# A change to a kernel

A Trainium2 kernel in Tile. Each change is traced through the code before it is run; then its result is given, and at the end why.

## The inputs

From the reference program:

~~~python
D_MODEL = 1024
BATCH = 1
SEQ = 512
DEPTH = 1
HEAD_DIM = 64
N_DIFF_HEADS = (D_MODEL // 2) // (2 * HEAD_DIM)
N_DIL_HEADS = (D_MODEL // 2) // HEAD_DIM
DIFF_WIDTH = N_DIFF_HEADS * 2 * HEAD_DIM
DIL_WIDTH = N_DIL_HEADS * HEAD_DIM
MIX_WIDTH = DIFF_WIDTH + DIL_WIDTH
D_FF = 256 * ((8 * D_MODEL // 3 + 255) // 256)
DILATED_CONFIGS = ((128, 1), (512, 4), (2048, 16))
NUM_BUCKETS = 32
MAX_DISTANCE = 2048
N_BIAS_COLS = 2 * N_DIFF_HEADS + N_DIL_HEADS
Q_BLOCK = 128
EPS = 1e-6
kernel_name = 'hybrid_diffattn_dilated_macaron'
_drawn_inputs = setup_inputs
def setup_inputs(seed: int = 0) -> dict:
    key = jax.random.key(seed)
    ks = jax.random.split(key, 20)
    f32 = jnp.float32
    nrm = lambda k, shape, scale: jax.random.normal(k, shape, f32) * scale
    gain = lambda k, shape: 1.0 + 0.05 * jax.random.normal(k, shape, f32)
    return {
        'x': jax.random.normal(ks[0], (BATCH, SEQ, D_MODEL), f32),
        'ffn1_norm': gain(ks[1], (DEPTH, D_MODEL)),
        'ffn1_w_gate': nrm(ks[2], (DEPTH, D_MODEL, D_FF), D_MODEL ** -0.5),
        'ffn1_w_up': nrm(ks[3], (DEPTH, D_MODEL, D_FF), D_MODEL ** -0.5),
        'ffn1_w_down': nrm(ks[4], (DEPTH, D_FF, D_MODEL), D_FF ** -0.5),
        'mix_norm': gain(ks[5], (DEPTH, D_MODEL)),
        'w_in': nrm(ks[6], (DEPTH, D_MODEL, 3 * MIX_WIDTH), D_MODEL ** -0.5),
        'lambda_q1': nrm(ks[7], (DEPTH, HEAD_DIM), 0.1),
        'lambda_k1': nrm(ks[8], (DEPTH, HEAD_DIM), 0.1),
        'lambda_q2': nrm(ks[9], (DEPTH, HEAD_DIM), 0.1),
        'lambda_k2': nrm(ks[10], (DEPTH, HEAD_DIM), 0.1),
        'subln_gain': gain(ks[11], (DEPTH, 2 * HEAD_DIM)),
        'w_out': nrm(ks[12], (DEPTH, MIX_WIDTH, D_MODEL), MIX_WIDTH ** -0.5),
        'ffn2_norm': gain(ks[13], (DEPTH, D_MODEL)),
        'ffn2_w_gate': nrm(ks[14], (DEPTH, D_MODEL, D_FF), D_MODEL ** -0.5),
        'ffn2_w_up': nrm(ks[15], (DEPTH, D_MODEL, D_FF), D_MODEL ** -0.5),
        'ffn2_w_down': nrm(ks[16], (DEPTH, D_FF, D_MODEL), D_FF ** -0.5),
        'rel_bias': nrm(ks[17], (NUM_BUCKETS, N_BIAS_COLS), 0.3),
        'final_norm': gain(ks[18], (D_MODEL,)),
    }
def setup_inputs(seed=0):
    import zlib
    import numpy as np
    out = dict(_drawn_inputs(seed))
    spreads = {}
    factors = {'lambda_k1': 25.056,
     'lambda_q2': 27.944,
     'lambda_k2': 42.028,
     'ffn2_norm': 3.125,
     'lambda_q1': 8.0,
     'mix_norm': 3.91}
    for name, (base, spread) in spreads.items():
        noise = np.random.default_rng([zlib.crc32(name.encode()), seed]).standard_normal(out[name].shape)
        drawn = base * np.exp(spread * noise) if base else spread * noise
        out[name] = __import__('jax').numpy.asarray(drawn.astype(out[name].dtype))
    for name, factor in factors.items():
        out[name] = (out[name] * factor).astype(out[name].dtype)
    return out
~~~

## The kernel

This version passes the check below. Parts that the changes do not touch are left out, as marked.

~~~python
import heapq
import math
from contextlib import ExitStack
import numpy as np
import concourse.bacc as _bacc
import concourse.bass as bass
import concourse.tile as _tile
from concourse import mybir
from concourse._compat import with_exitstack
from concourse.bass_utils import run_bass_kernel_spmd as _run
from concourse.masks import make_identity
F32 = mybir.dt.float32
# ... lines 13 to 17 left out
P = 128
S = 512
D = 1024
FF = 2816
KD = D // P
JF = FF // P
HD = 64
NQ = S // P
EPS = 1e-6
LAM0 = 0.8 - 0.6 * math.exp(-0.3 * 0)
NB = 32
MAXD = 2048
RL = 640
BIG = 1.0e30
LAM_MAX = 1.0e30
WARM = 7
DIRECT = (0, 7)
EARLY = (5, 3)
PAIRED = (6, 4)
PLAIN = 6
SEVEN = (("a11", "w", "b11"), ("s3", "z", "t3"), ("s2", "x", "t2"), ("a12", "w", "b21"),
         ("s1", "y", "t1"), ("a22", "x", "t4"), ("s4", "y", "b22"))
LAST_SEVEN = SEVEN[:4] + (SEVEN[5], SEVEN[4], SEVEN[6])
# ... lines 41 to 46 stand in the diff
PLACE = 1024 + 64
F32_MAX = 3.4028234e38
# ... lines 49 to 54 stand in the diff
    nc = tc.nc
    V, A, G, T = nc.vector, nc.scalar, nc.gpsimd, nc.tensor
    ctx.enter_context(tc.manual_schedule(engines={mybir.EngineType.PE}))
    cp = ctx.enter_context(tc.tile_pool(name="cp", bufs=1))
    sl = ctx.enter_context(tc.tile_pool(name="sl", bufs=1))
    tp = ctx.enter_context(tc.tile_pool(name="tp", bufs=2))
    wp = ctx.enter_context(tc.tile_pool(name="wp", bufs=3))
    sp = ctx.enter_context(tc.tile_pool(name="sp", bufs=4))
    pp = ctx.enter_context(tc.tile_pool(name="pp", bufs=4, space=PSUM))
    dp = ctx.enter_context(tc.tile_pool(name="dp", bufs=1, space=DRAM))
    def slot(i, nm, dt=F32):
        return sl.tile([P, S], dt, tag=f"slot{i}", name=nm)
    def mm_bank(nm):
        return pp.tile([P, S], F32, tag="mm", name=nm, bufs=4)
    cp.tile([P, 96], F32, tag="pad", name="pad")
    xh = [cp.tile([P, S], F32R, tag=f"xh{k}", name=f"xh{k}") for k in range(KD)]
    xl = [cp.tile([P, S], F32R, tag=f"xl{k}", name=f"xl{k}") for k in range(KD)]
# ... lines 72 to 74 left out
    x = [None] + [cp.tile([P, S], F32, tag=f"x{k}", name=f"x{k}")[:] for k in range(1, KD)]
    x0 = sp.tile([P, S + 4 * KD + 1], F32, tag="x0", name="x0", bufs=1)
    sm = x0[:, S:]
    x[0] = x0[:, :S]
    w_all = wp.tile([P, 6 * PLACE], F32R, tag="w", name="w", bufs=1)
# ... lines 80 to 84 left out
    def load_w(src, nm, n=1024, shift=0):
        raw = wp.tile([P, 1024], F32, tag="raw", name=f"raw_{nm}")
        nc.sync.dma_start(raw[:, :n], src)
        return (raw, *w_place(shift))
    def split_w(raw, h, l, a, b):
        A.copy(h[:, a:b], raw[:, a:b])
        V.tensor_tensor(l[:, a:b], raw[:, a:b], h[:, a:b].bitcast(F32), op=ALU.subtract)
    def get_w(src, nm, n=1024, shift=0):
        raw, h, l = load_w(src, nm, n, shift)
        split_w(raw, h, l, 0, n)
        return h, l
    def mm3(po, wh, wl, mh, ml, first, last, on=False):
        T.matmul(po, wh, mh, start=first, stop=False, skip_group_check=on)
        T.matmul(po, wh, ml, start=False, stop=False, skip_group_check=on)
        T.matmul(po, wl, mh, start=False, stop=last, skip_group_check=on)
    def gain(norm, k):
        return sm[:, norm * KD + k:norm * KD + k + 1]
    def split_x(k, norm, h, l, both=False):
# ... lines 103 to 108 left out
        V.scalar_tensor_tensor(l[:], x[k], g, h[:].bitcast(F32), op0=ALU.mult, op1=ALU.subtract)
    def early_x(nm):
        return ([slot(28 + k, f"eh{nm}{k}", F32R) for k in range(KD)],
                [slot(36 + k, f"el{nm}{k}", F32R) for k in range(KD)])
# ... lines 113 to 118 left out
            G.tensor_tensor(sq[:], sq[:], t[:], op=ALU.add)
    def rsqrt_steps(v, n, nm):
        yi = sp.tile([P, n], I32, tag=f"yi{n}", name=f"yi_{nm}", bufs=2)
        t = sp.tile([P, n], F32, tag=f"yt{n}", name=f"yt_{nm}", bufs=2)
        y = yi[:].bitcast(F32)
        def guess():
            V.tensor_single_scalar(yi[:], v.bitcast(I32), 1, op=ALU.logical_shift_right)
            V.tensor_scalar(yi[:], yi[:], -1.0, float(0x5F3759DF), op0=ALU.mult, op1=ALU.add)
        def newton():
            V.scalar_tensor_tensor(t[:], y, -0.5, y, op0=ALU.mult, op1=ALU.mult)
            V.tensor_tensor(t[:], t[:], v, op=ALU.mult)
            V.scalar_tensor_tensor(y, t[:], 1.5, y, op0=ALU.add, op1=ALU.mult)
        return y, [guess, newton, newton, newton]
    def rsqrt_small(v, n, nm):
        y, steps = rsqrt_steps(v, n, nm)
        for f in steps:
            f()
        return y
    def rstd(nm, res):
        def means():
            ps = pp.tile([P, S], F32, tag="s", name=f"st_{nm}", bufs=2)
            for i in range(NQ):
                T.matmul(ps[:, i:i + 1], sq[:, i * P:(i + 1) * P], ones_d[:, 0:1],
                         start=True, stop=True)
            v = sp.tile([P, NQ], F32, tag="nv", name=f"nv_{nm}", bufs=1)
            V.tensor_scalar_add(v[:], ps[:, :NQ], EPS)
            y = rsqrt_small(v[:], NQ, nm)
            col = res["col"] = sp.tile([P, NQ], F32, tag="rcol", name=f"rcol_{nm}", bufs=1)
            V.tensor_copy(col[:], y)
            dg = res["dg"] = tp.tile([P, S], F32, tag="ptb", name=f"dg_{nm}")
            for i in range(NQ):
                V.tensor_scalar_mul(dg[:, i * P:(i + 1) * P], ident[:], col[:, i:i + 1])
        def spread():
            pb = pp.tile([P, S], F32, tag="s", name=f"bc_{nm}", bufs=2)
            T.matmul(pb[:], ones_m[:], res["dg"][:], start=True, stop=True)
            bc = res["bc"] = cp.tile([P, S], F32, tag="rbc", name=f"rbc_{nm}")
            V.tensor_copy(bc[:], pb[:])
        return means, spread
    def ffn(wgu, wst, wd, wdg, n0, n1, norm, early, res, nm, hooks, ended, first=None,
# ... lines 158 to 169 stand in the diff
                bc = res["bc"]
                V.tensor_tensor(t1[:], pg[:], bc[:], op=ALU.mult)
                A.activation(t1[:], t1[:], AF.Silu)
                t2 = tp.tile([P, S], F32, tag="ob", name=f"t2{nm}{j}")
                V.tensor_tensor(t2[:], pu[:], bc[:], op=ALU.mult)
                V.tensor_tensor(t1[:], t2[:], t1[:], op=ALU.mult)
            else:
                A.activation(t1[:], pg[:], AF.Silu)
                V.tensor_tensor(t1[:], pu[:], t1[:], op=ALU.mult)
            activated(j, t1)
        def normed_x(p):
            for k in (2 * p, 2 * p + 1):
                n = slot(8 + k, f"nx{nm}{k}")
                nx.append(n)
                V.scalar_tensor_tensor(n[:], x[k], gain(norm, k), res["bc"][:],
                                       op0=ALU.mult, op1=ALU.mult)
                A.copy(xh[k][:], n[:])
                V.tensor_tensor(xl[k][:], n[:], xh[k][:].bitcast(F32), op=ALU.subtract)
        def t_places():
            rows = [tp.tile([P, 5 * HS], F32R, tag=f"pr{p % 2}", name=f"tt{nm}{p}")
                    for p in range(4)]
            more = tp.tile([P, 12 * HS], F32R, tag="tx", name=f"tx{nm}", bufs=1)
# ... lines 192 to 232 stand in the diff
        for j in range(PLAIN + 8, JF, 2):
# ... lines 234 to 240 stand in the diff
                ops.append((u, o))
                starts.append(now)
                now += PLAIN_STEP if u[0] == "p" else STEP
        starts.append(now)
        def rows(u):
            if u[0] == "d":
                return wdg[u[1], u[2]], wdg[u[1], u[2] + 1]
            return [wst[u[1] + i - n1][int(u[0] == "u")] for i in range(2)]
# ... lines 249 to 256 stand in the diff
            return PAIR_SLOTS[(u[1] - PLAIN) // 2 % 4][o:o + 2]
        sums, raws, second, made, half, g, hs = {}, {}, {}, {}, [], {}, {}
        def weight_sums(u):
            r0, r1 = rows(u)
            a11, a21, a22 = r0[:, :512], r1[:, :512], r1[:, 512:]
            sums[u] = []
            for i, (a, b) in enumerate(((a21, a22), (a11, a21))):
                t = slot(sum_slots(u)[i], f"s{2 * i + 1}{nm}{'_'.join(map(str, u))}")
# ... lines 265 to 270 stand in the diff
            for a in whole:
                t = wp.tile([P, 1024], F32, tag="raw", name=f"raw{len(raws[u])}{nm}{u[0]}")
                nc.sync.dma_start(t[:, :a.shape[-1]], a)
                raws[u].append(t)
        def source(t):
            u, o = ops[t]
            r0 = raws[u][0]
            if o[0] == "p":
                return r0[:, :PLAIN * P]
            return {"a11": r0[:, :512], "a12": r0[:, 512:], "a22": raws[u][-1][:, :512],
                    "s1": sums[u][0][:], "s3": sums[u][1][:], "s2": second.get(u),
                    "s4": second.get(u)}[o[0]]
        def total(t):
            u, o = ops[t]
            r0 = raws[u][0]
            if o[0] == "s2":
                s2 = second[u] = tp.tile([P, S], F32, tag="ob", name=f"s2{nm}{t}")[:]
                V.tensor_tensor(s2, sums[u][0][:], r0[:, :512], op=ALU.add)
            else:
                V.tensor_tensor(second[u], r0[:, 512:], second[u], op=ALU.add)
        def high(t):
            u, o = ops[t]
# ... lines 293 to 296 left out
            else:
                if not half:
                    h, l = w_place(ODD)
                    half.extend([(h[:, :512], l[:, :512]), (h[:, 512:], l[:, 512:])])
                    if t and ops[t - 1][1][0] == "p":
                        half.pop(0)
                made[t] = half.pop(0)
            A.copy(made[t][0], source(t))
        def low(t):
            h, l = made[t]
            V.tensor_tensor(l, source(t), h.bitcast(F32), op=ALU.subtract)
        def moving(u, block):
            if u[0] == "d":
                return [hs[PLAIN + 8 * u[1] + 2 * p][block] for p in range(4)]
            if block[0] == "b":
                k, c = int(block[1]) - 1, (left, right)[int(block[2]) - 1]
                return [(xh[2 * p + k][:, c], xl[2 * p + k][:, c]) for p in range(4)]
            i = ("t1", "t3", "t4", "t2").index(block)
            c = slice(i * HS, (i + 1) * HS)
            return [(th[p][i] if p == 3 else th[p][:, c], tl[p][:, c]) for p in range(4)]
        events, count = [], [0]
        def at(time, rank, f, *a):
            count[0] += 1
            heapq.heappush(events, (time, rank, count[0], f, a))
        def put(time, f, *a):
            at(time, 0, f, *a)
        def run(until):
            while events and events[0][0] <= until:
                _, _, _, f, a = heapq.heappop(events)
                f(*a)
        def add(o, a, b):
            V.tensor_tensor(o, a, b, op=ALU.add)
        def mul(o, a, b):
            V.tensor_tensor(o, a, b, op=ALU.mult)
        def less(o, a, b):
            V.tensor_tensor(o, a, b, op=ALU.subtract)
        def stt(o, a, f, b, op1):
            V.scalar_tensor_tensor(o, a, f, b, op0=ALU.mult, op1=op1)
        def product(t):
            u, o = ops[t]
            h, l = made.pop(t)
            if o[0] == "p":
                m = u[1]
                po = mm_bank(f"pd{nm}{m}")
                for k in range(PLAIN):
                    c = slice(k * P, (k + 1) * P)
                    mm3(po[:], h[:, c], l[:, c], ah[k][:], al[k][:], k == 0, k == PLAIN - 1)
                put(starts[t + 1], stt, x[m], po[:], 0.5, x[m], ALU.add)
                return
            if t == begin[u]:
                made[u] = {}
                for b, tag in zip("wxyz", bank_tags(u)):
                    made[u][b] = pp.tile([P, S], F32, tag=tag, name=f"p{b}{u[0]}{nm}{t}",
                                         bufs=4 if tag == "mm" else 2)[:, :HS]
            banks = made[u]
            seeded = o[0] not in ("a11", "s3")
            if t == 0 or ops[t - 1][1][0] == "p":
                T.matmul(banks[o[1]][:, :P], h[:, :P], moving(u, o[2])[0][0][:, :P],
                         start=True, stop=False, skip_group_check=True)
            for p, mv in enumerate(moving(u, o[2])):
                c = slice(p * P, (p + 1) * P)
                mm3(banks[o[1]], h[:, c], l[:, c], *mv, not seeded and p == 0, p == 3, seeded)
            if o[0] == "a11":
                at(starts[t + 1], -1, A.copy, banks["x"], banks["w"])
            elif o[0] == "s2":
                at(starts[t + 1], -1, A.copy, banks["y"], banks["x"])
            elif u[0] == "d":
                down_step(starts[t + 1], u, o[0], banks)
            else:
                pair_step(starts[t + 1], u, o[0], banks)
# ... lines 367 to 373 stand in the diff
            p7 = (sq if u[0] == "u" else res["bc"])[:, left]
            def silu(r, c, p, scale=1.0):
# ... lines 376 to 390 stand in the diff
                    put(t, add, res["bc"][:, right], py, p7)
                elif o == "a22":
                    put(t, add, p7, px, p7)
# ... lines 394 to 403 stand in the diff
                    put(t, mul, g0[:, left], pw, g0[:, left])
                elif o == "s1":
                    put(t, add, sq[:, right], py, p7)
                elif o == "a22":
                    put(t, add, sq[:, left], px, p7)
                    put(t, stt, g1[:], sq[:], -1.0, g1[:], ALU.mult)
                elif o == "s4":
                    put(t, mul, g0[:, right], py, g0[:, right])
                    kept(j, t - STEP, t - 3 * STEP, t)
        def kept(j, t1, t0, t2):
            g0, g1 = g[j][0], g[j][1]
            def cast(o, a):
                A.copy(o, a)
            def rest(o, a, h):
                V.tensor_tensor(o, a, h.bitcast(F32), op=ALU.subtract)
            def parts(t, h, l, a):
                put(t, cast, h, a)
                put(t + STEP, rest, l, a, h)
            if j < PLAIN:
                for r, t in ((1, t1), (0, t2)):
                    h = ah[j + r] = slot(j + r, f"ah{nm}{j + r}", F32R)
                    l = al[j + r] = slot(JF + j + r, f"al{nm}{j + r}", F32R)
                    parts(t + STEP, h[:], l[:], g[j][r][:])
                return
            places = [lambda n=n, i=i: slot(i, f"h{n}{nm}{j}", F32R)
                      for n, i in enumerate(PAIR_SLOTS[(j - PLAIN) // 2 % 4])]
            t = {}
            def b11():
                t["b"] = places[0]()
                A.copy(t["b"][:, left], g0[:, left])
            def b2():
                t["h2"] = places[1]()
                A.copy(t["h2"][:], g1[:])
# ... lines 437 to 439 left out
            def t0_parts():
                t["h0"] = places[3]()
                A.copy(t["h0"][:], g0[:])
# ... lines 443 to 445 left out
            def t1_parts():
                t["h1"] = places[5]()
                A.copy(t["h1"][:], g1[:])
            def t1_rest():
                t["l1"] = places[6]()
                rest(t["l1"][:], g1[:], t["h1"][:])
                b = hs[j] = {"b11": (t["b"][:, left], t["b"][:, right])}
                for n, i, c in (("b21", 2, left), ("b22", 2, right), ("t1", 0, left),
                                ("t3", 0, right), ("t4", 1, left), ("t2", 1, right)):
                    b[n] = t[f"h{i}"][:, c], t[f"l{i}"][:, c]
            put(t0 + STEP, b11)
            put(t0 + 2 * STEP, lambda: rest(t["b"][:, right], g0[:, left], t["b"][:, left]))
            put(t1 + STEP, b2)
            n = max(t1, t2)
            put(n, less, g0[:, left], g0[:, left], g0[:, right])
            put(n + STEP, b2_rest)
            put(n + STEP, less, g0[:, right], g1[:, right], g0[:, right])
            at(n + 2 * STEP, 0.5, t0_parts)
            put(n + 2 * STEP, stt, g1[:, right], g1[:, right], -1.0, g0[:, left], ALU.subtract)
            put(n + 2 * STEP, stt, g1[:, left], g1[:, right], -1.0, g1[:, left], ALU.subtract)
            at(n + 3 * STEP, 5, t1_parts)
            late = STEP * (1 + (j > n1))
            at(n + 3 * STEP + late, 1, t0_rest)
            at(n + 4 * STEP + late, 1, t1_rest)
        def down_step(t, u, o, banks):
            _, group, m = u
            pw, px, py, pz = (banks[b] for b in "wxyz")
            p7 = res["bc"][:, left]
            x0_, x1_ = x[m], x[m + 1]
            if o == "s3":
                put(t, A.copy, p7, pz)
                for c in (left, right):
                    put(t + STEP, stt, x1_[:, c], p7, -0.5, x1_[:, c], ALU.add)
            elif o == "a12":
                put(t, stt, x0_[:, left], pw, 0.5, x0_[:, left], ALU.add)
            elif o == "s1":
                put(t, stt, x1_[:, right], py, -0.5, x1_[:, right], ALU.add)
            elif o == "a22":
                put(t, stt, x1_[:, left], px, -0.5, x1_[:, left], ALU.add)
            else:
                put(t, stt, x0_[:, right], py, 0.5, x0_[:, right], ALU.add)
            if last is not None and u == units[-1]:
# ... lines 488 to 494 stand in the diff
                    at(starts[t] - 2 * PLAIN_STEP, 1, load, u)
                    at(starts[t] - 3 * STEP, 3, high, t)
                    at(starts[t] - 2 * STEP, 2.5, low, t)
                else:
                    if t == begin[u]:
                        if u != units[0]:
                            time, s0 = starts[t] - 14 * STEP, sum_slots(u)
                            if s0 in seen:
                                time = max(time, starts[begin[seen[s0]] + 2])
# ... lines 504 to 511 stand in the diff
                        else:
                            at(starts[t] - 5 * STEP, 2, total, t)
                    at(starts[t] - 4 * STEP, 3, high, t)
                    if o[0] == "a11" and t and ops[t - 1][1][0] != "p":
                        at(starts[t] - 2 * STEP, 0.5, low, t)
                    else:
                        at(starts[t] - 3 * STEP, 2.5, low, t)
                at(starts[t], 4, product, t)
# ... lines 520 to 547 stand in the diff
            else:
# ... lines 549 to 555 stand in the diff
                        o = kk * 256 + c * P
                        mm3(pt[:], wh[:, o:o + P], wl[:, o:o + P], mv[0][k][:], mv[1][k][:],
                            k == 0, k == KD - 1)
                    if (j, k) in hooks:
# ... lines 560 to 575 stand in the diff
    G.memset(ones_d[:], 1.0 / D)
    A.copy(one[:], ones_d[:])
    warm = pp.tile([P, S], F32, tag="s", name="warm", bufs=2)
    for i in range(WARM):
        T.matmul(warm[:, :P], ones_m[:], ones_m[:], start=True, stop=True)
    heads = [[mm_bank(f"p{c}a{j}") for c in "gu"] for j in range(2)]
    sqts = {}
    early = early_x("a")
    def add_square(k):
        V.tensor_tensor(sq[:], sq[:], sqts[k][:], op=ALU.add)
    with tc.manual_schedule(engines={mybir.EngineType.DVE, mybir.EngineType.Activation}):
        for t in range(4):
            raw = wp.tile([P, 1024], F32, tag="raw", name=f"raw_f{t}")
            h, l = w_place()
            for kk in range(2):
                k = 2 * t + kk
                if k == 0:
# ... lines 593 to 596 left out
                for c0, c1 in pieces:
                    nc.sync.dma_start(raw[:, c0:c1], wf[t, :, c0:c1])
                split_x(k, 0, early[0][k], early[1][k], k == 0)
                for c0, c1 in pieces:
                    split_w(raw, h, l, c0, c1)
                if k == 0:
                    square_x(0)
                else:
                    sqts[k] = slot(4 + k, f"sqt{k}")
# ... lines 606 to 608 left out
                for j in range(2):
                    for c in range(2):
                        o = kk * 512 + (2 * j + c) * P
                        mm3(heads[j][c][:], h[:, o:o + P], l[:, o:o + P],
                            early[0][k][:], early[1][k][:], k == 0, k == KD - 1)
        add_square(KD - 1)
# ... lines 615 to 626 left out
    def bias_rows():
        oh, rb, ac = bias_in
        bv = tp.tile([P, 1280], F32, tag="pr1", name="bv")[:16, :RL]
        for c0 in (0, 320):
            pb = pp.tile([P, S], F32, tag="s", name=f"pbias{c0}", bufs=2)
            T.matmul(pb[:16, :320], rb, oh[:, c0:c0 + 320], start=True, stop=True)
            V.tensor_tensor(bv[:, c0:c0 + 320], ac[:, c0:c0 + 320], pb[:16, :320],
                            op=ALU.subtract)
        nc.gpsimd.dma_start(dt_[:], bv)
    def strip(h, i):
        b = slot(8 + i, f"strip{h}")
# ... lines 638 to 641 left out
    n1 = {}
    means, spread = rstd("n1", n1)
    means()
    def squared(m, t, put):
        if m == 1:
            put(t + STEP, A.activation, sq[:], x[m], AF.Square)
# ... lines 648 to 650 left out
            sqt[0] = tp.tile([P, S], F32, tag="ptb", name=f"sqd{m}")
            A.activation(sqt[0][:], x[m], AF.Square)
        put(t + STEP, square)
        put(t + 2 * STEP, lambda: V.tensor_tensor(sq[:], sq[:], sqt[0][:], op=ALU.add))
    def to_mixer(m, t, put):
        g = gain(1, m)
        put(t + STEP, lambda: A.activation(xh[m][:], x[m], AF.Copy, scale=g))
        squared(m, t, put)
        put(t + 2 * STEP, lambda: V.scalar_tensor_tensor(xl[m][:], x[m], g, xh[m][:].bitcast(F32),
                                                  op0=ALU.mult, op1=ALU.subtract))
    ffn(wgu1, wst1, wd1, wdg1, EARLY[0], PAIRED[0], 0, early, n1, "a", {(2, 2): spread}, to_mixer,
# ... lines 662 to 665 left out
    V.tensor_tensor(lp, lt[:, 0:2, :], lt[:, 2:4, :], op=ALU.mult)
    ls = sp.tile([P, 2], F32, tag="lme", name="ls", bufs=1)
    V.reduce_sum(ls[:], lp, axis=AX.X)
    A.activation(ls[:], ls[:], AF.Exp)
    V.tensor_tensor(nlam[:], ls[:, 1:2], ls[:, 0:1], op=ALU.subtract)
    V.tensor_scalar_add(nlam[:], nlam[:], -LAM0)
    V.tensor_tensor(keep[:], nlam[:], nlam[:], op=ALU.subtract)
# ... lines 673 to 678 left out
    V.tensor_scalar(kap_eps[:], kap[:], EPS, kap[:], op0=ALU.mult, op1=ALU.mult)
    V.tensor_scalar(kap_top[:], kap[:], F32_MAX, kap[:], op0=ALU.mult, op1=ALU.mult)
    V.tensor_scalar_mul(sub8[:], sm[:, 4 * KD:4 * KD + 1], 1.0 - LAM0)
    plan = ["v0", "q0", "q1", "v1", "q2", "q3", "q4", "v2", "q5", "q6", "v3", "q7"]
    v_end = [8 * plan.index(f"v{u // 2}") + 8 for u in range(8)]
    at = {}
    def put(t, rank, f, *a):
        at.setdefault(t, []).append((rank, f, a))
    units, chunks = [], []
    held = {}
    def unit(src, nm, shift=0):
        units.append((src, nm, 1024, shift))
        return len(units) - 1
    loaded, ready, later = {}, {}, []
    def load(n):
        if n < len(units) and n not in loaded:
            loaded[n] = load_w(*units[n])
            ready[n] = loaded[n][1:]
    def high(n, c):
        raw, h, l = loaded[n]
        A.copy(h[:, c:c + 512], raw[:, c:c + 512])
    def low(n, c):
        raw, h, l = loaded[n]
        V.tensor_tensor(l[:, c:c + 512], raw[:, c:c + 512], h[:, c:c + 512].bitcast(F32),
                        op=ALU.subtract)
    def prep(n, now=False):
        if n >= len(units):
            return
        load(n)
        for c in (0, 512):
            if now:
                split_w(*loaded[n], c, c + 512)
            else:
                later.append((lambda c=c: high(n, c), lambda c=c: low(n, c)))
    def ahead(n):
        prep(n + 2)
        load(n + 3)
        return ready[n]
    vt = {}
    def v_chunks(qr):
        vi, hf = qr // 2, qr % 2
        us = [unit(wv[qr, c], f"v{qr}{c}", WIDE) for c in range(2)]
        st = {}
        def chunk(c):
# ... lines 723 to 728 left out
            wh, wl = ready[us[kh]]
            xs = slice(i * P, (i + 1) * P)
            if c == 0:
                T.matmul(po[:, :P], xh[0][:, xs], wh[:, :P], start=True, stop=True)
            for k in range(4 * kh, 4 * kh + 4):
                o = (k % 4) * 256
                T.matmul(po, xh[k][:, xs], wh[:, o:o + 256], start=k == 0, stop=False)
                T.matmul(po, xl[k][:, xs], wh[:, o:o + 256], start=False, stop=False)
                T.matmul(po, xh[k][:, xs], wl[:, o:o + 256], start=False, stop=k == KD - 1)
            if kh == 1:
                if hf == 0:
                    vt[vi, i] = slot(vi * 4 + i, f"v{vi}{i}")
                A.activation(vt[vi, i][:, hf * 256:hf * 256 + 256], po, AF.Copy,
# ... lines 742 to 746 left out
    lo, hi = slice(0, 64), slice(64, 128)
    def qk_chunks(u):
        us = [unit(wqk[u, hf], f"qk{u}{hf}") for hf in range(2)]
        st = {}
        def chunk(k):
# ... lines 752 to 754 left out
            wh, wl = ahead(us[k // 4]) if k % 4 == 0 else ready[us[k // 4]]
            for c, pt in ((0, st["pq"]), (1, st["pk"])):
                o = (k % 4) * 256 + c * P
                mm3(pt[:], wh[:, o:o + P], wl[:, o:o + P], xh[k][:], xl[k][:],
                    k == 0, k == KD - 1)
        def tiles():
            b0 = 31 + (u % 2) * 6
            qk[u] = [slot(b0 + i, f"{n}{u}", F32R)
                     for i, n in enumerate(("q0", "q1", "k0", "k1", "l0", "l1"))]
            return qk[u]
        def scaled():
            tq = st["tq"] = slot(28, f"tq{u}")
            tk = st["tk"] = slot(30, f"tk{u}")
            V.scalar_tensor_tensor(tq[:], st["pq"][:], -(HD ** -0.5), held["bc"][:],
                                   op0=ALU.mult, op1=ALU.mult)
            V.tensor_tensor(tk[:], st["pk"][:], held["bc"][:], op=ALU.mult)
            return tq, tk
        def evac_q():
            q0, q1, k0, k1, l0, l1 = tiles()
            tq, tk = scaled()
            A.copy(k0[lo, :], tk[lo, :])
            A.copy(k1[hi, :], tk[hi, :])
            A.copy(q0[lo, :], tq[lo, :])
            A.copy(q1[hi, :], tq[hi, :])
        def evac_k():
# ... lines 780 to 785 left out
            for a, b, kx, lx in ((lo, hi, k0, l0), (hi, lo, k1, l1)):
                V.tensor_tensor(lx[a, :], tk[a, :], kx[a, :].bitcast(F32), op=ALU.subtract)
                other_half(lx, a, b)
            for a, b, qx in ((lo, hi, q0), (hi, lo, q1)):
                V.tensor_tensor(qx[b, :], tq[a, :], qx[a, :].bitcast(F32), op=ALU.subtract)
        def evac_now():
            q0, q1, k0, k1, l0, l1 = tiles()
            tq, tk = scaled() if u != 7 else (st["tq"], st["tk"])
            for a, b, qx, kx, lx in ((lo, hi, q0, k0, l0), (hi, lo, q1, k1, l1)):
                A.copy(qx[a, :], tq[a, :])
                V.tensor_tensor(qx[b, :], tq[a, :], qx[a, :].bitcast(F32), op=ALU.subtract)
                A.copy(kx[a, :], tk[a, :])
                A.copy(kx[b, :], tk[a, :])
                V.tensor_tensor(lx[a, :], tk[a, :], kx[a, :].bitcast(F32), op=ALU.subtract)
            for a, b, lx in ((lo, hi, l0), (hi, lo, l1)):
                A.copy(lx[b, :], lx[a, :].bitcast(F32))
# ... lines 802 to 805 left out
        elif u in DIRECT:
# ... lines 807 to 810 left out
        return [lambda k=k: chunk(k) for k in range(KD)]
    mh, ml = [None] * KD, [None] * KD
    def attention(u, s):
        diff = u < 4
        st = {}
        def begin():
            st["b"] = [strip(2 * u + m, (u % 2) * 2 + m) for m in range(2)]
            st["pr"] = [tp.tile([P, 1280], F32, tag=f"pr{m}", name=f"pr{u}{m}") for m in range(2)]
            t = sp.tile([P, 9, NQ], F32, tag="mx", name=f"small{u}", bufs=3)
            for i, n in enumerate(("mx", "ls", "rl")):
                st[n] = t[:, 2 * i:2 * i + 2, :]
            for i, n in enumerate(("cc", "cs", "ss")):
                st[n] = t[:, 6 + i, :]
        def score(m, i):
# ... lines 825 to 828 left out
            ps = pp.tile([P, S], F32, tag="s", name=f"sc{u}{m}{i}", bufs=2)
            qi = slice(i * P, (i + 1) * P)
            T.matmul(ps[:, :n], qs[:, qi], ks[:, :n], start=True, stop=False)
            T.matmul(ps[:, :n], qs[:, qi], ls[:, :n], start=False, stop=True)
            pi = st["pr"][m][:, OFF[i]:OFF[i] + w]
            V.tensor_tensor_reduce(out=pi, in0=ps[:, :w], in1=st["b"][m][:, w - 1::-1],
# ... lines 835 to 838 left out
        def combine(i):
            V.reciprocal(st["rl"][:, :, i:i + 1], st["ls"][:, :, i:i + 1])
            if diff:
                c = st["cc"][:, i:i + 1]
                V.scalar_tensor_tensor(c, st["ls"][:, 0, i:i + 1], nlam[:],
                                       st["rl"][:, 1, i:i + 1], op0=ALU.mult, op1=ALU.mult)
                ri = slice(OFF[i], OFF[i] + (i + 1) * P)
                p0, p1 = st["pr"]
                V.scalar_tensor_tensor(p0[:, ri], p1[:, ri], c, p0[:, ri],
                                       op0=ALU.mult, op1=ALU.add)
        def turn(m, i):
            w = (i + 1) * P
            pt = pp.tile([P, S], F32, tag="t", name=f"pt{u}{m}{i}", bufs=2)
# ... lines 852 to 854 left out
            ptb = tp.tile([P, S], F32, tag="ptb", name=f"ptb{u}{m}{i}", bufs=2)
            if (u, m, i) == (6, 1, NQ - 1):
                V.tensor_copy(ptb[:, :w], pt[:, :w])
            else:
                A.copy(ptb[:, :w], pt[:, :w])
# ... lines 860 to 952 left out
    def wo_mm(m, ks):
        wh, wl = ready[wo_units[m]]
# ... lines 955 to 975 left out
    with tc.manual_schedule(engines={mybir.EngineType.PE, mybir.EngineType.DVE,
                                     mybir.EngineType.Activation}):
# ... lines 978 to 1015 left out
    def last(t, o, put):
        left, right = slice(0, HS), slice(HS, S)
# ... lines 1018 to 1030 left out
    def final_means(hh):
        ps = pp.tile([P, S], F32, tag="mm", name=f"st_n4{hh}", bufs=4)
# ... lines 1033 to 1072 left out
    n3 = {}
# ... lines 1074 to 1078 left out
_OUT_SHAPE = [D, S]
# ... lines 1080 to 1087 left out
def _shape_constants():
# ... lines 1089 to 1092 left out
    mult = ((d <= 128) * 1 + (d % 4 == 0) * 1 + (d % 16 == 0) * 1) * ok
# ... lines 1094 to 1097 left out
def kernel(x, ffn1_norm, ffn1_w_gate, ffn1_w_up, ffn1_w_down, mix_norm, w_in,
# ... lines 1099 to 1152 left out
    args = [nc.dram_tensor(n + "_dram", arrays[n].shape, mybir.dt.from_np(arrays[n].dtype),
                           kind="ExternalInput").ap() for n in _INS]
    args.append(nc.dram_tensor("out_0_dram", _OUT_SHAPE, F32, kind="ExternalOutput").ap())
# ... lines 1156 to 1159 left out
~~~

## The check

Each version is built for the chip and then run in the instruction-level simulator with its race detector on. The run must end, and the outputs must be finite and agree with the reference within bounds. A version can fail by a data race, a semaphore race, a deadlock, NaN or inf, wrong values, a read of memory that it has not written, or a refusal by the build. The simulator fills memory that was never written with NaN and refuses most reads of bytes that still belong to an earlier tile. Tile gives a tile its slot at its first write; tiles of one tag take their slots in the order in which the code first writes them, while other ready work may be reordered; a deadlock over slots is found when the kernel is built.

## Change 1, to the kernel above

~~~diff
--- before.py
+++ after.py
@@ -41,6 +41,7 @@
 PAIR_SLOTS = ((6, 7, 16, 17, 18, 19, 20), (28, 29, 30, 31, 32, 33, 21),
               (34, 35, 36, 37, 38, 39, 40), (41, 42, 12, 13, 43, 14, 15))
 GROUP_SUMS = (((8, 9), (10, 11), (8, 9), (10, 11)), ((8, 9), (10, 11), (0, 1), (2, 3)))
+FIRST_SUMS, FIRST_GATES = (20, 21), (41, 42)
 STEP, PLAIN_STEP = 1410, 4080
 HS = S // 2
 ODD, WIDE = 13, 51
@@ -49,6 +50,14 @@
 PSUM = bass.MemoryType.PSUM
 DRAM = bass.MemoryType.DRAM
 OFF = [0, 128, 384, 768]
+FIRST = [("sums", -10000, 1, 0, 0), ("sums", -9000, 1, 1, 0), ("rests", -8900, 1, 0, 0),
+         ("sums", -7500, 1, 2, 0), ("rests", -7400, 1, 1, 0), ("sums", -6000, 1, 3, 0),
+         ("rests", -5900, 1, 2, 0), ("rests", -3100, 1, 3, 0), ("part", -2700, 9, -1, 0),
+         ("sums", -1400, 0, 0, 1), ("sums", 1400, 0.2, 1, 1), ("rests", 1400, 0.3, 0, 1),
+         ("part", 1400, 0, 0, 0),
+         ("sums", 2800, 0.3, 2, 1), ("rests", 2800, 0.4, 1, 1), ("sums", 4200, 0.3, 3, 1),
+         ("rests", 4200, 0.4, 2, 1), ("rests", 5600, 0.4, 3, 1),
+         ("part", 11 * 1410, 2.6, -1, 1), ("part", 12 * 1410, 2.6, 0, 1)]
 @with_exitstack
 def tile_macaron(ctx: ExitStack, tc, xs, xT, wf, wgu1, wst1, wd1, wdg1, wqk, wv, wo, wgu2, wst2, wd2,
                  wdg2, lams, relb, onehot, addc, out):
@@ -158,12 +167,17 @@
             bias=None, last=None):
         eh, el = early
         ah, al, due = [None] * JF, [None] * JF, []
-        nx, th, tl = [], [], []
+        nx, th, tl, held_parts = [], [], [], {}
         def activated(j, t):
             h = ah[j] = slot(j, f"ah{nm}{j}", F32R)
             l = al[j] = slot(JF + j, f"al{nm}{j}", F32R)
-            A.copy(h[:], t[:])
-            V.tensor_tensor(l[:], t[:], h[:].bitcast(F32), op=ALU.subtract)
+            parts = (lambda: A.copy(h[:], t[:]),
+                     lambda: V.tensor_tensor(l[:], t[:], h[:].bitcast(F32), op=ALU.subtract))
+            if j >= n0 - 1:
+                held_parts[j] = parts
+            else:
+                for f in parts:
+                    f()
         def gate(j, pg, pu):
             t1 = tp.tile([P, S], F32, tag="ptb", name=f"t1{nm}{j}")
             if j < n0:
@@ -192,41 +206,37 @@
             tl.extend(t[:, :4 * HS] for t in rows)
             th.extend(more[:, 4 * p * HS:4 * (p + 1) * HS] for p in range(3))
             th.append([t[:, 4 * HS:] for t in rows])
-        def normed_t(p):
-            if p == 0:
+        def t_sums(p, i):
+            if not th:
                 t_places()
             t0, t1 = nx[2 * p], nx[2 * p + 1]
             u0, u1 = slice(0, HS), slice(HS, S)
-            V.tensor_tensor(t0[:, u0], t0[:, u0], t0[:, u1], op=ALU.subtract)
-            V.tensor_tensor(t0[:, u1], t1[:, u1], t0[:, u1], op=ALU.subtract)
-            V.scalar_tensor_tensor(t1[:, u1], t1[:, u1], -1.0, t0[:, u0],
-                                   op0=ALU.mult, op1=ALU.subtract)
-            V.scalar_tensor_tensor(t1[:, u0], t1[:, u1], -1.0, t1[:, u0],
-                                   op0=ALU.mult, op1=ALU.subtract)
-            for i, t in enumerate((t0, t1)):
+            if i == 0:
+                V.tensor_tensor(t0[:, u0], t0[:, u0], t0[:, u1], op=ALU.subtract)
+                V.tensor_tensor(t0[:, u1], t1[:, u1], t0[:, u1], op=ALU.subtract)
+            else:
+                V.scalar_tensor_tensor(t1[:, u1], t1[:, u1], -1.0, t0[:, u0],
+                                       op0=ALU.mult, op1=ALU.subtract)
+                V.scalar_tensor_tensor(t1[:, u0], t1[:, u1], -1.0, t1[:, u0],
+                                       op0=ALU.mult, op1=ALU.subtract)
+            t = nx[2 * p + i]
+            if p < 3:
+                A.copy(th[p][:, i * S:(i + 1) * S], t[:])
+            else:
+                for q, u in enumerate((u0, u1)):
+                    A.copy(th[p][2 * i + q], t[:, u])
+        def t_rests(p, i):
+            t = nx[2 * p + i]
+            if p < 3:
                 c = slice(i * S, (i + 1) * S)
-                if p < 3:
-                    A.copy(th[p][:, c], t[:])
-                    V.tensor_tensor(tl[p][:, c], t[:], th[p][:, c].bitcast(F32), op=ALU.subtract)
-                else:
-                    for q, u in enumerate((u0, u1)):
-                        h = th[p][2 * i + q]
-                        A.copy(h, t[:, u])
-                        V.tensor_tensor(tl[p][:, i * S + q * HS:i * S + (q + 1) * HS], t[:, u],
-                                        h.bitcast(F32), op=ALU.subtract)
-        def up(j):
-            wh, wl = up_w[j]
-            pu = ups[j] = pp.tile([P, S], F32, tag="t", name=f"pu{nm}{j}", bufs=2)
-            for k in range(KD):
-                o = k // 2 * P + k % 2 * 4 * P
-                o = slice(o, o + P)
-                mm3(pu[:], wh[:, o], wl[:, o], xh[k][:], xl[k][:], k == 0, k == KD - 1)
-                yield k
-        def up_weights(j):
-            up_w[j] = get_w(wst[j - n1][1], f"su{nm}{j}")
-        ups, up_w = {}, {}
+                V.tensor_tensor(tl[p][:, c], t[:], th[p][:, c].bitcast(F32), op=ALU.subtract)
+            else:
+                for q in range(2):
+                    V.tensor_tensor(tl[p][:, i * S + q * HS:i * S + (q + 1) * HS],
+                                    t[:, q * HS:(q + 1) * HS],
+                                    th[p][2 * i + q].bitcast(F32), op=ALU.subtract)
         left, right = slice(0, HS), slice(HS, S)
-        units = [("g", n1)]
+        units = [("g", n1), ("u", n1)]
         for j in range(n1 + 2, PLAIN + 8, 2):
             units += [("g", j), ("u", j)]
         units += [("p", m) for m in range(5)] + [("d", 0, m) for m in range(0, KD, 2)]
@@ -234,7 +244,14 @@
             units += [("g", j), ("u", j)]
         units += [("p", m) for m in range(5, KD)] + [("d", 1, m) for m in range(0, KD, 2)]
         ops, begin, starts, now = [], {}, [], 0
-        for u in units:
+        pair = units[:2]
+        for o in (SEVEN[i] for i in (0, 3, 1, 2, 4, 5, 6)):
+            for u in pair:
+                begin.setdefault(u, len(ops))
+                ops.append((u, o))
+                starts.append(now)
+                now += STEP
+        for u in units[2:]:
             begin[u] = len(ops)
             seven = LAST_SEVEN if last is not None and u == units[-1] else SEVEN
             for o in (("p",),) if u[0] == "p" else seven:
@@ -249,8 +266,8 @@
         def sum_slots(u):
             if u[0] == "d":
                 return GROUP_SUMS[u[1]][u[2] // 2]
-            if u == units[0]:
-                return PAIR_SLOTS[0][:2]
+            if u in pair:
+                return (PAIR_SLOTS[0][:2], FIRST_SUMS)[u[0] == "u"]
             if u[1] == PLAIN + 8:
                 return GROUP_SUMS[0][u[0] == "u"]
             o = 2 if u[0] == "g" else 4
@@ -265,6 +282,17 @@
                 nc.sync.dma_start(t[:], a)
                 nc.gpsimd.dma_start(t[:], b, accum_op=ALU.add)
                 sums[u].append(t)
+        def load_first():
+            g[n1] = [slot(i, f"g{r}{nm}{n1}") for r, i in enumerate(FIRST_GATES)]
+            for u in pair:
+                raws[u] = [wp.tile([P, 1024], F32, tag="raw", name=f"raw0{nm}{u[0]}")]
+                nc.sync.dma_start(raws[u][0][:], rows(u)[0])
+        def load_ends():
+            t = wp.tile([P, 1024], F32, tag="raw", name=f"raw1{nm}")
+            for i, u in enumerate(pair):
+                e = t[:, i * 512:(i + 1) * 512]
+                nc.sync.dma_start(e, rows(u)[1][:, 512:])
+                raws[u].append(e)
         def load(u):
             raws[u] = []
             whole = [wd[u[1]]] if u[0] == "p" else [rows(u)[0], rows(u)[1][:, 512:]]
@@ -367,7 +395,9 @@
         def bank_tags(u):
             seq = [v for v in units if v[0] != "p"]
             n = seq.index(u)
-            return ("mm",) * 4 if n == 0 or n % 2 else ("s", "t", "t", "s")
+            if n % 2 == 0:
+                return ("mm",) * 4
+            return ("t", "s", "s", "t") if n == 1 and last is not None else ("s", "t", "t", "s")
         def pair_step(t, u, o, banks):
             j = u[1]
             pw, px, py, pz = (banks[b] for b in "wxyz")
@@ -376,15 +406,12 @@
                 if r not in g.setdefault(j, {}):
                     g[j][r] = tp.tile([P, S], F32, tag="ptb", name=f"g{r}{nm}{j}")
                 A.activation(g[j][r][:, c], p, AF.Silu, scale=scale)
-            def times_up(r, c):
-                mul(g[j][r][:, c], ups[j + r][:, c], g[j][r][:, c])
             if o == "s3":
                 put(t, A.copy, p7, pz)
             elif u[0] == "g":
                 if o == "a12":
                     if j == n1:
                         put(t, silu, 0, left, pw)
-                        put(t + STEP, times_up, 0, left)
                     else:
                         at(t + STEP, 3.5, silu, 0, left, pw)
                 elif o == "s1":
@@ -394,10 +421,6 @@
                     put(t + 2 * STEP * (j > n1), silu, 1, slice(0, S), res["bc"][:], -1.0)
                 elif o == "s4":
                     put(t, silu, 0, right, py)
-                    if j == n1:
-                        put(t, times_up, 1, slice(0, S))
-                        put(t + STEP, times_up, 0, right)
-                        kept(j, t, t - 2 * STEP, t + STEP)
             else:
                 g0, g1 = g[j][0], g[j][1]
                 if o == "a12":
@@ -488,7 +511,7 @@
                 last(t, o, put)
             elif group == 1 and o in ("a22", "s4"):
                 ended(m + (o == "a22"), t, put)
-        def pipeline():
+        def schedule():
             seen = {}
             for t, (u, o) in enumerate(ops):
                 if o[0] == "p":
@@ -504,8 +527,11 @@
                             seen[s0] = u
                             if u == ("g", PLAIN + 10):
                                 time += STEP
+                            if u in pair:
+                                time = -7.0 * 1360
                             at(time, 1, weight_sums, u)
-                        at(starts[t] - 7 * STEP, 1.5, load, u)
+                        if u not in pair:
+                            at(starts[t] - 7 * STEP, 1.5, load, u)
                     if o[0] in ("s2", "s4"):
                         if t == begin["u", n1 + 2] + 2:
                             at(starts[t] - 4 * STEP, 0.6, total, t)
@@ -520,28 +546,30 @@
             if bias is not None:
                 at(starts[begin["p", 5]], 5, bias[0])
                 at(starts[begin["d", 1, 0] + 2], 5, bias[1])
-            up_weights(n1 + 1)
-            for i in range(2):
-                for k in up(n1 + i):
-                    prepared(n1 + i, k)
-                    run((8 * i + k - 15) * 680)
-            run(1 << 40)
+            at(-10880, 1, load_first)
+            at(-2 * 1360, 1, load_ends)
+            for i, (f, *v) in enumerate(FIRST):
+                f = {"sums": t_sums, "rests": t_rests, "part": lambda j, i: held_parts[n0 + j][i]()}[f]
+                at(*v[:2], f, *v[2:])
         j0 = 0
         if first is not None:
             j0 = 2
             due += first
         prepare = {(n0 - 2 + p // 2, 1 + p % 2 * 4): (normed_x, p) for p in range(4)}
-        prepare.update({(n0, 3): (normed_t, 0), (n0, 7): (normed_t, 1),
-                        (n0 + 1, 3): (normed_t, 2), (n0 + 2, 0): (normed_t, 3)})
         def prepared(j, k):
             if (j, k) in prepare:
                 f, p = prepare[j, k]
                 f(p)
+            if j == n0:
+                run((k - 7) * 1360 - 1)
         order = ExitStack()
         for j in range(j0, n1):
             if j == n0:
-                order.enter_context(tc.manual_schedule(engines={mybir.EngineType.SP,
-                                                                mybir.EngineType.Pool}))
+                split = [get_w(wgu[j, hf], f"gu{nm}{j}_{hf}") for hf in range(2)]
+                order.enter_context(tc.manual_schedule(engines={
+                    mybir.EngineType.SP, mybir.EngineType.Pool, mybir.EngineType.DVE,
+                    mybir.EngineType.Activation}))
+                schedule()
             mv = (eh, el) if j < n0 else (xh, xl)
             if j == 2 and first is not None:
                 pg, pu = [pp.tile([P, S], F32, tag="t", name=f"p{c}{nm}2", bufs=2) for c in "gu"]
@@ -549,7 +577,7 @@
                 pg = mm_bank(f"pg{nm}{j}")
                 pu = mm_bank(f"pu{nm}{j}")
             for hf in range(2):
-                wh, wl = get_w(wgu[j, hf], f"gu{nm}{j}_{hf}")
+                wh, wl = split[hf] if j == n0 else get_w(wgu[j, hf], f"gu{nm}{j}_{hf}")
                 for kk in range(4):
                     k = hf * 4 + kk
                     for c, pt in ((0, pg), (1, pu)):
@@ -560,16 +588,14 @@
                         hooks[j, k]()
                         while due and "bc" in res:
                             gate(*due.pop(0))
-                    if (j, k) == (n1 - 1, 5):
-                        up_weights(n1)
+                    if (j, k) == (n0 - 1, 4):
+                        weight_sums(units[0])
                     prepared(j, k)
-                    if (j, k) == (n0, 0):
-                        weight_sums(units[0])
             due.append((j, pg, pu))
             while due and "bc" in res:
                 gate(*due.pop(0))
-        with order, tc.manual_schedule(engines={mybir.EngineType.DVE, mybir.EngineType.Activation}):
-            pipeline()
+        with order:
+            run(1 << 40)
     G.memset(ones_m[:], 1.0)
     few = sp.tile([P, 10], F32, tag="few", name="few", bufs=1)
     ones_d, one, nlam, keep, kap, kap_eps, kap_top, sub8, eps, root = (few[:, i:i + 1] for i in range(10))
~~~

### Trace

1. Hunks in order.
 - Constants: `FIRST_SUMS = (20, 21)`, `FIRST_GATES = (41, 42)`, and a timed list `FIRST`.
 - `activated`: for `j >= n0 - 1` the high copy and low subtract go to `held_parts[j]`.
 - `normed_t` is split into `t_sums` and `t_rests`; `up`, `ups` and `up_weights` are removed.
 - `units` begins `("g", n1), ("u", n1)`, and the pair's 14 ops alternate.
 - `sum_slots` gains the pair's case. `load_first` and `load_ends` use tag "raw".
 - `bank_tags` changes parity and gains a case for `last`.
 - `pair_step` loses `times_up` and the early `kept`.
 - `pipeline` becomes `schedule`, called at `j == n0` with DVE and Activation now in manual order. `prepared` calls `run` inside the `n0` loop.

2. Op order, for the first ffn (n0=5, n1=6). Indices (0,3,1,2,4,5,6) give t=0 g a11, 1 u a11, 2 g a12, 3 u a12, 4 and 5 s3, 6 and 7 s2, 8 and 9 s1, 10 and 11 a22, 12 and 13 s4. Each takes one STEP of 1410.
 Does a12 add into w before w is copied to x? The copy for g a11 is `at(starts[t + 1], -1, A.copy, banks["x"], banks["w"])`, at starts[1]; the product of a12 on w is at starts[2]. The copy is traced first, so the dependency runs the right way.

3. t sums. `t_sums(p, 0)` changes t0 only and `t_sums(p, 1)` changes t1 only, reading t0's left half. For p=0, sums are at -10000 and -1400, rests at -8900 and 1400. For p=3 they are -6000 and 4200, with rests at -3100 and 5600. Blocks t1 and t3 come from i=0, t4 and t2 from i=1. `normed_x` runs at (3,1), (3,5), (4,1) and (4,5), so nx is complete before (5,0), where `run(-9521)` first takes -10000. The first reader of i=1 data is t=6 at 8460, after 5600. Closed.

4. Raw buffers. "raw" has 3 slots; `split` consumes both gu tiles before `schedule()`. Then raw0 for g, raw0 for u and raw1 fill three. The next unit, g8, begins at starts[14], so its load stands at 7 STEP. Its DMA waits for the release of raw0g, whose last reader is the `total` of t=12 at starts[12] - 5 STEP = 7 STEP, rank 2. That DVE instruction does not need the load, so the SP queue waits without a cycle.

5. Slots. Sums for g in 6 and 7, for u in 20 and 21; activations of j=0..5 take 0..5 and 22..27, nx takes 8..15. `kept` writes slot 6 from `b11`, after the s1 parts of g have read it. Slots 41 and 42 held `el` tiles, read last by j=4. No overlap is seen in order.

6. Gates. `load_first` sets `g[n1] = [slot(i, f"g{r}{nm}{n1}") for r, i in enumerate(FIRST_GATES)]`, a list. `silu` still says `if r not in g.setdefault(j, {}):` and then `g[j][r] = tp.tile([P, S], F32, tag="ptb", ...)`. Does the test see the preset gates? On a dictionary it asks for a key. On a list it asks whether 0 or 1 equals one of the two tiles. An integer does not equal a tile, so the test is true, and every call replaces the entry with a new "ptb" tile. Slots 41 and 42 are never written for the pair.

7. Consequence for content. The calls for j=6 are silu(0, left) at starts[3], tile A; silu(1, all) at starts[11], tile B; and silu(0, right) at starts[13], tile C. At u s4 (t=13, rank 4) g0 is C. `kept` then reads `g0[:, left]` from C, whose left half was never written. That alone would be a bad read.

8. Can A get its slot at all? "ptb" is in `tp`, which has bufs=2. The earlier ptb tiles in code order are `t1` of j=4 and of j=5 from `gate`. For j >= 4 their readers are the held parts:
 - j=4: high at -2700, low at `("part", 11 * 1410, 2.6, -1, 1)`.
 - j=5: high at 1400, low at `("part", 12 * 1410, 2.6, 0, 1)`.
 So both slots stay occupied until DVE subtracts at 11 and 12 STEP.
 A's first write is the Activation silu at 3 STEP. It must wait for the t1 of j=4 to be released, hence for the DVE subtract at 11 STEP.

9. Does DVE reach 11 STEP without A? u a12 is t=3; it gives `put(t, mul, g0[:, left], pw, g0[:, left])` at starts[4]. The product is traced at starts[3] rank 4, after the silu at rank 0, so g0 is A. This mul stands on DVE at 4 STEP, ahead of the subtract at 11 STEP, and DVE is under `tc.manual_schedule` through `order`, entered at j == n0, so it is not reordered. The Trainium skill's VectorE queue is strict FIFO as well. The cycle is: silu into A waits for the subtract of j=4; that subtract stands behind the mul; the mul reads what silu writes. No other slot of "ptb" exists.
 The second ffn (n0=3, n1=4) has the same pattern with j=2 and 3.

10. Is gate(5) traced before these events? j=5's `due` is emptied after its loop, before `run(1 << 40)`; the last `run` inside the loop has limit -1. So its tile precedes A in code order, and `held_parts[5]` exists for the part at 1400. The cycle stands.

11. Banks. For the first ffn, u has w, z in "s" and x, y in "t". The seed copies need set written-bits in "t"; j=2 wrote both "t" banks over 512 columns (`first` path). For the second ffn x and y move to "s". There `rstd` writes `ps[:, i:i + 1]` four times with `start=True`. By the Trainium skill's PSUM page each such matmul clears its whole bank's bits, leaving only column 3 set. If that bank is x's or y's last user, the seed would be overwritten. The lines that call the second ffn are left out, so this remains only possible.

12. Weighing. The slot cycle of steps 8 and 9 holds on every schedule and is met while slots are assigned, at build. The unwritten left half of C (certain, but only at run time) and the bits in "s" (possible) come after it. Forecast: the build stops on a deadlock over the "ptb" slots.

Verdict before the run: it deadlocks (chance of passing: 4 in 100).

### Result

The version deadlocked.

~~~text
DeadlockException: Deadlock detected!
Tile raw0ag_872 (needed by I-873, InstDMACopy from kernel.py::301) is waiting for a slot of tag 'raw' of pool 'wp' (bufs=3); all of that tag's slots are held by raw0ag_631, raw0au_633, raw1a_704.
Tile g0a6_802 (needed by I-803, InstActivation from kernel.py::408) is waiting for a slot of tag 'ptb' of pool 'tp' (bufs=2); all of that tag's slots are held by t1a4_603, t1a5_720.
If the tiles on a line above must be live at the same time, raise bufs= for their tag or give some of them another tag.
  line 1182, in kernel: with _tile.TileContext(nc) as tc:
~~~

## Trying a fix

Step 6 found it, and steps 8 and 9 its cycle: g0a6_802 waits for a "ptb" slot held by t1a4_603 and t1a5_720. The raw0ag_872 line follows from it. The gates must be a dictionary, so that silu's key test finds the preset tiles.

~~~diff
--- before.py
+++ after.py
@@ -284,5 +284,5 @@
                 sums[u].append(t)
         def load_first():
-            g[n1] = [slot(i, f"g{r}{nm}{n1}") for r, i in enumerate(FIRST_GATES)]
+            g[n1] = {r: slot(i, f"g{r}{nm}{n1}") for r, i in enumerate(FIRST_GATES)}
             for u in pair:
                 raws[u] = [wp.tile([P, 1024], F32, tag="raw", name=f"raw0{nm}{u[0]}")]
~~~

Keys 0 and 1 are now present, so the three silu calls of the first pair write slots 41 and 42, and both halves of one g0. Those slots wait only for early readers on the PE. The pair takes no "ptb" slot, so DVE reaches both held subtracts and the raw tiles are released. The remaining risk is the second feed-forward: its seeded banks in "s" may lack written-bits, which would give wrong values. Chance of passing: 70 in 100.

The patched version gave wrong values.

~~~text
output 0 (1, 512, 1024): relative error 1.447e-01 (under 2e-2 is asked for); farthest at (0, 484, 372): -0.012897918000817299 for 0.937479555606842
~~~

### A second try, on top of the first

The run shows that the first fault is gone: the build ends, and another fault that it hid now shows, a relative error of 0.1447, farthest at (0, 484, 372). Step 11 named the likely cause. In the last ffn `bank_tags` puts x and y of the first u unit in "s". `rstd` writes four single columns of an "s" bank with `start=True`; each clears the bank's bits, so only column 3 keeps its bit. `spread` fills the other "s" bank. Likely nothing else uses "s" before the pair. `A.copy` then seeds x or y without setting bits, and the first `start=False` matmul overwrites the seed. A repair can set the bits of both seeded banks over HS columns before the copies. Doing so in `product` covers whatever tag `bank_tags` gives.

~~~diff
--- before.py
+++ after.py
@@ -378,4 +378,8 @@
                                          bufs=4 if tag == "mm" else 2)[:, :HS]
             banks = made[u]
+            if u == pair[1] and o[0] == "a11":
+                for b in "xy":
+                    T.matmul(banks[b], h[:, :P], moving(u, o[2])[0][0],
+                             start=True, stop=True, skip_group_check=True)
             seeded = o[0] not in ("a11", "s3")
             if t == 0 or ops[t - 1][1][0] == "p":
~~~

Each added matmul sets the bits of all 256 used columns, and the later copies replace its data, so the seeds survive the accumulation. The copies are traced afterwards and wait for it. The banks are taken earlier, at the product of t=1, whose earlier holders no longer depend on the pair, so a new deadlock is unlikely. The remaining doubt is whether left-out lines or another order fault cause the wrong values. Chance of passing: 77 in 100.

The patched version passed the check.

The run confirms the patch: the added matmuls on x and y removed the wrong values. With the first patch it cures both faults, though it was not run on a chip. The run does not show which bank lacked bits, nor, as the matmuls run in both feed-forwards, in which of them, and that nothing else writes "s" in between was a guess at left-out lines. The patch gives up a little: the matmuls also run in the first ffn, where j=2 had set the "t" bits, and claim x and y earlier.

## Why change 1 failed

A preset entry counts only if the test that guards its creation can see it, and a slot is freed only after its last reader. The first part comes from how `in` works on a list, the second from the slot message. Before the change nothing was preset: `setdefault` made the dictionary, and `activated` ran both parts at once, so no reader was held back.

The second rule is from the Trainium skill's PSUM page: a ScalarE write sets no written-bits, so a seed survives only where the PE has left them set. Before the change, the first unit's four banks were "mm" banks, which full-width `pg` and `pu` had filled. The next u unit had x and y in "t", which `up` had filled over 512 columns for two `j`. The change removed `up` and put x and y of the last ffn's first u unit in "s", where a `means` bank keeps its bits on one column if nothing else has written it since.

On a chip. The build stops while the instructions are being ordered, so no program exists and nothing reaches a chip.

The trace in hindsight. The forecast was right for the build. Steps 6, 8 and 9 decided it: the list test, the two occupied slots, and the `mul` at 4 STEP ahead of the subtracts at 11 and 12 STEP.

The unwritten left half of tile C (step 7) goes with the dictionary. Step 11 left the bits in "s" as only possible. The runs bear it out: with the deadlock gone the values were wrong, and the patched version, which sets the bits of x and y before the seed copies, passed. The call of the second ffn is left out, so what else uses "s" before the pair cannot be read. Step 9's remark on the second ffn rests on the same call, though `EARLY` and `PAIRED` give its 3 and 4.

To carry over. When a change fills an entry in advance that other code tests with `in`, check that the container's type gives that test the meaning the code relies on. Where reads are deferred on a manually ordered engine, check that no instruction standing ahead of the deferred read needs a new tile that must take the slot held for that read. When a seeded accumulation moves to another bank, find the last `start=True` matmul on that bank and check that it and the matmuls after it set the bits of every seeded column.
